# A change to a kernel

A Trainium2 kernel in Tile for eight cores. Each change is traced through the code before it is run; then its result is given, and at the end why.

## The inputs

From the reference program:

~~~python
D_MODEL = 1024
BATCH = 1
SEQ = 1024
DEPTH = 1
CHUNK = 64
HEAD_DIM = 64
SB_HEADS = 8
SB_WIDTH = SB_HEADS * HEAD_DIM
SW_Q_HEADS = 8
SW_KV_HEADS = 2
SW_GROUP = SW_Q_HEADS // SW_KV_HEADS
SW_WIDTH = SW_Q_HEADS * HEAD_DIM
SW_KV_WIDTH = SW_KV_HEADS * HEAD_DIM
WINDOW = 128
WINDOW_CHUNKS = WINDOW // CHUNK
Q_BLOCK = 128
N_BRANCH = 2
IN_WIDTH = 3 * SB_WIDTH + SW_WIDTH + 2 * SW_KV_WIDTH + N_BRANCH * D_MODEL
IN_SPLITS = (SB_WIDTH, 2 * SB_WIDTH, 3 * SB_WIDTH,
             3 * SB_WIDTH + SW_WIDTH,
             3 * SB_WIDTH + SW_WIDTH + SW_KV_WIDTH,
             3 * SB_WIDTH + SW_WIDTH + 2 * SW_KV_WIDTH,
             3 * SB_WIDTH + SW_WIDTH + 2 * SW_KV_WIDTH + D_MODEL)
PEER_HEADS = 8
PEER_NKEYS = 128
PEER_EXPERTS = PEER_NKEYS * PEER_NKEYS
PEER_QDIM = 256
PEER_HALF = PEER_QDIM // 2
PEER_TOPK = 16
PEER_BLOCK = 128
RMS_EPS = 1e-6
kernel_name = 'hybrid_sb_swa_peer_adaln_block'
_drawn_inputs = setup_float32
def setup_float32(seed: int = 0) -> dict:
    key = jax.random.key(0)
    ks = jax.random.split(key, 16)
    f32 = jnp.float32
    d = D_MODEL
    return {
        'x': jax.random.normal(ks[0], (BATCH, SEQ, d), f32),
        'c': jax.random.normal(ks[1], (BATCH, d), f32),
        'w_ada': jax.random.normal(ks[2], (DEPTH, d, 6 * d), f32) * d ** -0.5,
        'b_ada': jax.random.normal(ks[3], (DEPTH, 6 * d), f32) * 0.01,
        'norm1_g': 1.0 + 0.02 * jax.random.normal(ks[4], (DEPTH, d), f32),
        'w_in': jax.random.normal(ks[5], (DEPTH, d, IN_WIDTH), f32) * d ** -0.5,
        'sb_proj': jax.random.normal(ks[6], (DEPTH, SB_WIDTH, d), f32) * SB_WIDTH ** -0.5,
        'sw_proj': jax.random.normal(ks[7], (DEPTH, SW_WIDTH, d), f32) * SW_WIDTH ** -0.5,
        'sw_sinks': jax.random.normal(ks[8], (DEPTH, SW_Q_HEADS), f32),
        'w_out': jax.random.normal(ks[9], (DEPTH, d, d), f32) * d ** -0.5,
        'norm2_g': 1.0 + 0.02 * jax.random.normal(ks[10], (DEPTH, d), f32),
        'peer_wq': jax.random.normal(ks[11], (DEPTH, d, PEER_HEADS * PEER_QDIM), f32) * d ** -0.5,
        'peer_sub_keys': jax.random.normal(ks[12], (DEPTH, PEER_HEADS, 2, PEER_NKEYS, PEER_HALF), f32) * PEER_HALF ** -0.5,
        'peer_u': jax.random.normal(ks[13], (DEPTH, PEER_EXPERTS, d), f32) * d ** -0.5,
        'peer_v': jax.random.normal(ks[14], (DEPTH, PEER_EXPERTS, d), f32) * PEER_HEADS ** -0.5,
        'final_g': 1.0 + 0.02 * jax.random.normal(ks[15], (d,), f32),
    }
def setup_float32(seed=0):
    import zlib
    import numpy as np
    out = dict(_drawn_inputs(seed))
    spreads = {}
    factors = {'b_ada': 3.125,
     'norm1_g': 3.929,
     'sw_sinks': 187.392,
     'norm2_g': 10.487,
     'final_g': 22.541}
    for name, (base, spread) in spreads.items():
        noise = np.random.default_rng([zlib.crc32(name.encode()), seed]).standard_normal(out[name].shape)
        drawn = base * np.exp(spread * noise) if base else spread * noise
        out[name] = jnp.asarray(drawn.astype(out[name].dtype))
    for name, factor in factors.items():
        out[name] = (out[name] * factor).astype(out[name].dtype)
    return out
def setup_inputs():
    return {k: jnp.asarray(v).astype(jnp.bfloat16) for k, v in setup_float32(0).items()}
~~~

## The kernel

This version passes the check below.

~~~python
from concourse import mybir
import concourse.bass as bass
BF = mybir.dt.bfloat16
H = mybir.dt.float16
F = mybir.dt.float32
FR = mybir.dt.float32r
I32 = mybir.dt.int32
A = mybir.ActivationFunctionType
O = mybir.AluOpType
X = mybir.AxisListType.X
GROUPS = [list(range(8))]
NEG = -1.0e6
KB = 1024
CORES = ("core_a", "core_b", "hbm")
def input_shard_spec():
    return {
        "w_ada": (None, None, CORES),
        "b_ada": (None, CORES),
        "peer_u": (None, CORES, None),
        "peer_v": (None, CORES, None),
        "sw_sinks": (None, CORES),
    }
def kernel(tc, ins, outs):
    with tc.sbuf_pool(name="sb", bufs=1) as P, tc.psum_pool(name="ps", bufs=1) as PS:
        body(tc, ins, outs, P, PS)
def body(tc, ins, outs, P, PS, dbg=None, stop=None):
    nc = tc.nc
    v, s, g, pe = nc.vector, nc.scalar, nc.gpsimd, nc.tensor
    uid = [0]
    def T(shape, dt, kb, name):
        uid[0] += 1
        return P.tile(shape, dt, name=f"{name}_{uid[0]}", tag=f"{name}_{uid[0]}", offset=int(kb * KB))
    def PA(name, dt=F):
        return PS.tile([128, 1024], dt, name=name, tag="A", bufs=2)
    def PB(name, dt=F):
        return PS.tile([128, 512 if dt == F else 1024], dt, name=name, tag="B", bufs=2)
    def P1(name, tag, dt=F):
        return PS.tile([128, 512 if dt == F else 1024], dt, name=name, tag=tag, bufs=1)
    def exchange(out, in_, **kw):
        with tc.collective(replica_groups=GROUPS, shared_outs=[out], sems=1) as cc:
            (r,) = cc.sems
            inc = cc.remote_dma_broadcast_einops(out, in_, remote_sem=r, **kw)
            cc.wait_inc(r, inc, acquire=[out])
    ident = T([128, 128], BF, 168, "ident")
    identh = T([128, 128], H, 168.25, "identh")
    identf = T([128, 128], F, 168.5, "identf")
    sbmask = T([128, 128], BF, 169, "sbmask")
    swbias = T([128, 256], BF, 169.25, "swbias")
    iota_b = T([128, 128], BF, 169.75, "iota_b")
    modT = T([128, 8, 6], F, 170, "modT")
    smallv = T([128, 128], F, 170.25, "smallv")
    fg_b = T([128, 1024], BF, 170.75, "fg_b")
    g1_b = T([128, 1024], F, 172.75, "g1_b")
    E8 = T([8, 8, 128], FR, 176.75, "E8")
    x1 = T([128, 1024], F, 184.75, "x1")
    xown = T([128, 1024], BF, 188.75, "xown")
    nidx = T([128, 128], I32, 190.75, "nidx")
    payl = T([128, 50], I32, 191.25, "payl")
    gvec = T([128, 2, 8], F, 191.5, "gvec")
    pid = nc.sync.partition_id()
    kvh = pid // 4
    cvec = T([128, 8], BF, 166, "cvec")
    bada = T([1, 768], BF, 0, "bada")
    gb16 = T([8, 2, 128], BF, 1.5, "gb16")
    sink1 = T([128, 1], BF, 167.75, "sink1")
    wada = T([128, 8, 768], BF, 96, "wada")
    wb = T([128, 8, 640], BF, 128, "wb")
    nc.sync.dma_start(out=cvec[:], in_=ins["c"][0].rearrange("(p k) -> p k", k=8))
    nc.sync.dma_start(out=bada[:], in_=ins["b_ada"][:, :])
    wv = ins["w_ada"][0].rearrange("(p k) n -> p k n", k=8)
    for q in range(2):
        nc.sync.dma_start(out=wada[:, 4 * q:4 * q + 4, :], in_=wv[:, 4 * q:4 * q + 4, :])
    nc.sync.dma_start(out=gb16[:, 0, :], in_=ins["norm1_g"][0].rearrange("(k p) -> k p", p=128))
    nc.sync.dma_start(out=gb16[:, 1, :], in_=ins["norm2_g"][0].rearrange("(k p) -> k p", p=128))
    nc.sync.dma_start(out=sink1[:], in_=ins["sw_sinks"][0:1, 0:1].to_broadcast([128, 1]))
    wi = ins["w_in"][0].rearrange("(k p) n -> p k n", p=128)
    for hf in range(2):
        nc.sync.dma_start(out=xown[hf * 64:hf * 64 + 64, :], in_=ins["x"][0, bass.ds(pid * 64 + hf * 512, 64), :])
    cols = ((0, 64, pid * 64 + 1536), (64, 64, pid * 64), (128, 64, kvh * 64 + 2048), (192, 64, pid * 64 + 512),
            (256, 64, pid * 64 + 1024), (320, 64, kvh * 64 + 2176), (384, 128, pid * 128 + 2304), (512, 128, pid * 128 + 3328))
    for c0, n, src in cols[:4]:
        nc.sync.dma_start(out=wb[:, :, c0:c0 + n], in_=wi[:, :, bass.ds(src, n)])
    onesf = T([128, 128], F, 4, "onesf")
    zc = T([128, 128], F, 4.5, "zc")
    mf = T([128, 128], F, 5, "mf")
    iot = T([128, 128], F, 5.5, "iot")
    d0 = T([128, 256], F, 6, "d0")
    d1 = T([128, 256], F, 7, "d1")
    slopes = T([128, 8], F, 2.25, "slopes")
    slope = T([128, 1], F, 2.5, "slope")
    nhalf = smallv[:, 112:113]
    g.memset(nhalf, -0.5)
    g.memset(onesf[:], 1.0)
    g.affine_select(identf[:], onesf[:], pattern=[[-1, 128]], compare_op=O.is_equal, fill=0.0, base=0, channel_multiplier=1)
    v.tensor_copy(ident[:], identf[:])
    v.tensor_copy(identh[:], identf[:])
    g.memset(zc[:], 0.0)
    g.affine_select(mf[:], zc[:], pattern=[[-1, 128]], compare_op=O.is_gt, fill=NEG, base=0, channel_multiplier=1)
    v.tensor_copy(sbmask[:], mf[:])
    g.iota(iot[:], pattern=[[1, 128]], base=0, channel_multiplier=0, allow_small_or_imprecise_dtypes=True)
    v.tensor_copy(iota_b[:], iot[:])
    v.tensor_copy(E8[:], identf[0:8, 0:8].unsqueeze(2).to_broadcast([8, 8, 128]))
    for h in range(8):
        g.memset(slopes[:, h:h + 1], -8.0 * 2.0 ** (-(h + 1)))
    nc.sync.dma_start(out=slope[:], in_=slopes[:, bass.ds(pid, 1)])
    g.iota(nidx[:], pattern=[[1, 128]], base=0, channel_multiplier=0)
    off = 0
    for a in range(8):
        n = 16 // (a + 1)
        g.iota(payl[:, off:off + n], pattern=[[1, n]], base=16 * a, channel_multiplier=0)
        off += n
    g.iota(payl[:, 42:50], pattern=[[16, 8]], base=128, channel_multiplier=0)
    with tc.high_priority(offset=-300):
        g.iota(d0[:], pattern=[[-1, 256]], base=128, channel_multiplier=1, allow_small_or_imprecise_dtypes=True)
        v.tensor_scalar(d1[:], d0[:], -1.0, None, op0=O.mult)
        v.tensor_tensor(d0[:], d0[:], d1[:], O.max)
        v.tensor_scalar(d0[:], d0[:], slope[:, 0:1], None, op0=O.mult)
        v.memset(d0[0:64, 0:64], NEG)
        v.memset(d0[0:64, 192:256], NEG)
        v.memset(d0[64:128, 0:128], NEG)
        v.tensor_copy(swbias[:], d0[:])
    csf = T([128, 8], F, 166.25, "csf")
    csh = T([128, 8], H, 166.5, "csh")
    one1 = T([1, 1], H, 166.75, "one1")
    mymod = T([128, 6], F, 167, "mymod")
    s.activation(csf[:], cvec[:], A.Silu)
    v.tensor_copy(csh[:], csf[:])
    v.memset(one1[:], 1.0)
    ps_m = PB("ps_m")
    for j in range(6):
        for k in range(8):
            pe.matmul(ps_m[:, j:j + 1], wada[:, k, j * 128:(j + 1) * 128], csh[:, k:k + 1], start=(k == 0), stop=False)
        pe.matmul(ps_m[:, j:j + 1], bada[0:1, j * 128:(j + 1) * 128], one1[:], start=False, stop=True)
    v.tensor_copy(mymod[:], ps_m[:, 0:6])
    exchange(modT[:], mymod[:], repeat="R p j -> S p R j")
    mod = modT[:].rearrange("p r j -> p (r j)")
    ps_g = PB("ps_g", BF)
    for i in range(2):
        pe.transpose(ps_g[:, i * 8:i * 8 + 8], gb16[0:8, i, :], ident[0:8, 0:8])
    v.tensor_copy(gvec[:].rearrange("p a k -> p (a k)"), ps_g[:, 0:16])
    a1, a2 = smallv[:, 32:40], smallv[:, 40:48]
    v.scalar_tensor_tensor(a1, mod[:, 8:16], 1.0, gvec[:, 0, :], O.add, O.mult)
    v.scalar_tensor_tensor(a2, mod[:, 32:40], 1.0, gvec[:, 1, :], O.add, O.mult)
    ssc = smallv[:, 0:2]
    xn1 = T([128, 1024], H, 8, "xn1")
    hown = [T([128, 4, 128], H, 80 + n, "hown") for n in range(2)]
    hT = [T([128, 8, 4, 128], H, 112 + 8 * n, "hT") for n in range(2)]
    s.activation(xn1[:], xown[:], A.Square, scale=1.0 / 32.0, accum_out=ssc[:, 0:1])
    v.tensor_scalar(ssc[:, 1:2], ssc[:, 0:1], 1e-6, None, op0=O.add)
    g.tensor_tensor(ssc[:, 1:2], ssc[:, 1:2], nhalf, O.pow)
    v.tensor_scalar(xn1[:], xown[:], ssc[:, 1:2], None, op0=O.mult)
    pxs = [P1("pxa", "C", H), P1("pxb", "D", H)]
    for n in range(2):
        for k in range(4):
            b = n * 4 + k
            pe.transpose(pxs[k % 2][:, b * 128:(b + 1) * 128], xn1[:, b * 128:(b + 1) * 128], identh[:])
    for n in range(2):
        for k in range(4):
            b = n * 4 + k
            src = pxs[k % 2][:, b * 128:(b + 1) * 128]
            if k % 2 == 0:
                v.tensor_scalar(hown[n][:, k, :], src, a1[:, b:b + 1], mod[:, b:b + 1], op0=O.mult, op1=O.add)
            else:
                s.activation(hown[n][:, k, :], src, A.Identity, bias=mod[:, b:b + 1], scale=a1[:, b:b + 1])
    with tc.collective(replica_groups=GROUPS, shared_outs=[hT[0][:], hT[1][:]], sems=2) as cc:
        incs = [cc.remote_dma_broadcast_einops(hT[n][:], hown[n][:], remote_sem=cc.sems[n], repeat="R p k t -> S p R k t") for n in range(2)]
        for n in range(2):
            cc.wait_inc(cc.sems[n], incs[n], acquire=[hT[n][:]])
    E = mybir.EngineType
    ordered = dict(engines={E.PE, E.DVE, E.Activation, E.Pool})
    with tc.manual_schedule(engines={E.SP}):
        v.tensor_copy(wb[0:1, 0, 256:257], hown[1][0:1, 0, 0:1])
        for c0, n, src in cols[4:]:
            nc.sync.dma_start(out=wb[:, :, c0:c0 + n], in_=wi[:, :, bass.ds(src, n)])
        urs = []
        uv = ins["peer_u"][0].rearrange("(a p) d -> p a d", p=128)
        def uload(q):
            ur = T([128, 4, 1024], BF, (64, 72, 56, 64)[q], "ur")
            if q < 3:
                g.tensor_copy(ur[0:1, 0, 0:1], hT[1][0:1, 0, 0, 0:1])
            nc.sync.dma_start(out=ur[:], in_=uv[:, 4 * q:4 * q + 4, :])
            urs.append(ur)
        uload(0)
        projs = [T([128, 4, 1024], BF, 138, "projs"), T([128, 4, 1024], BF, 176.75, "projs")]
        wo = T([128, 8, 1024], BF, 96, "wo")
        g.tensor_copy(projs[0][0:1, 0, 0:1], hT[1][0:1, 0, 0, 0:1])
        g.tensor_copy(wo[0:1, 0, 0:1], hT[1][0:1, 0, 0, 0:1])
        uload(1)
        for i, n in enumerate(("sb_proj", "sw_proj")):
            nc.sync.dma_start(out=projs[i][:], in_=ins[n][0].rearrange("(q p) n -> p q n", p=128))
        nc.sync.dma_start(out=wo[:], in_=ins["w_out"][0].rearrange("(k p) n -> p k n", p=128))
        uload(2)
        nc.sync.dma_start(out=fg_b[:], in_=ins["final_g"][:].unsqueeze(0).to_broadcast([128, 1024]))
    row8 = T([8, 128], FR, 167.5, "row8")
    ps_t2 = PB("ps_t2")
    pe.transpose(ps_t2[0:8, 0:128], mod[:, 16:24], identf[:])
    v.tensor_copy(row8[:], ps_t2[0:8, 0:128])
    for n in range(2):
        ps_g1 = PB("ps_g1")
        for a in range(4):
            pe.matmul(ps_g1[:, a * 128:(a + 1) * 128], E8[:, 4 * n + a, :], row8[:], start=True, stop=True)
        s.mul(g1_b[:, n * 512:(n + 1) * 512], ps_g1[:], 0.5)
    qT = T([128, 1024], FR, 148, "qT")
    kT = [T([128, 1024], FR, 184.75, "kT"), T([128, 1024], FR, 152, "kT")]
    v.memset(kT[0][64:128, :].bitcast(F), 0.0)
    v.memset(kT[1][0:64, :].bitcast(F), 0.0)
    warm = smallv[:, 26:27]
    with tc.manual_schedule(**ordered):
        pps = {}
        for n in (0, 1):
            pp = PA("pp")
            for i in (1, 0):
                pps[i, n] = pp[:, i * 512:(i + 1) * 512]
        for m in range(2):
            for n in (0, 1):
                for i in (1, 0):
                    for k in range(4):
                        pe.matmul(pps[i, n].rearrange("p (a t) -> p a t", a=8), wb[:, 4 * m + k, i * 128:(i + 1) * 128],
                                  hT[m][:, :, k, 64 * n:64 * n + 64], start=(m == 0 and k == 0), stop=(m == 1 and k == 3))
        s.activation(warm, nhalf, A.Softplus)
        for n in (0, 1):
            ns = slice(n * 512, (n + 1) * 512)
            v.tensor_copy(kT[1][64:128, ns], pps[1, n][64:128])
            v.tensor_copy(kT[0][0:64, ns], pps[1, n][0:64])
            s.copy(qT[:, ns], pps[0, n])
    def zmm(j, tag="A"):
        z = PA("z") if tag == "A" else PB("z")
        W = 128 * (j + 1)
        for n in range((W + 511) // 512):
            c0, c1 = n * 512, min(W, n * 512 + 512)
            pe.matmul(z[:, c0:c1], qT[:, j * 128:(j + 1) * 128], kT[1][:, c0:c1], start=True, stop=True, skip_group_check=True)
            if c1 == W:
                pe.matmul(z[:, W - 128:W], ident[:], sbmask[:], start=False, stop=True, skip_group_check=True)
        return z, W
    sinkc = smallv[:, 48:49]
    v.tensor_copy(sinkc, sink1[:])
    mx, nm, den, es = smallv[:, 56:64], smallv[:, 64:72], smallv[:, 72:80], smallv[:, 80:88]
    pw = T([128, 8, 256], H, 0, "pw")
    pT = T([128, 8, 256], H, 4, "pT")
    vt = T([128, 8, 128], H, 156, "vt")
    gss = [T([128, 8, 2, 64], H, 158 + 2 * n, "gs") for n in range(2)]
    grs = [T([128, 8, 2, 64], H, 162 + 2 * n, "gr") for n in range(2)]
    UTs = [T([128, 12, 8, 128], BF, 32, "UT"), T([128, 4, 8, 128], BF, 56, "UT")]
    def UT(e):
        return UTs[e // 12][:, e % 12]
    Ls, zs, ats, scs = {}, {}, {}, {}
    def first(j):
        off = 8 * KB + 512 * sum(range(j + 2, 9))
        z, W = zmm(j)
        Ls[j] = T([128, W], F, off / KB, "L")
        s.activation(Ls[j][:], z[:, 0:W], A.Softplus, scale=0.125)
    def scan(j):
        L = Ls[j]
        v.tensor_tensor_scan(L[:, ::-1], L[:, ::-1], L[:, ::-1], 0.0, O.add, O.max)
    def second(j):
        zs[j] = zmm(j, "A" if j > 3 else "B")
    def wsub(j):
        z, W = zs[j]
        L = Ls[j]
        v.scalar_tensor_tensor(L[:], z[:, 0:W], 0.125, L[:], O.mult, O.subtract)
    def expw(j):
        ats[j] = T([128, 128 * (j + 1)], H, (28.25, 27.75, 27, 26, 26.25, 24.75, 23, 21)[j], "at")
        s.activation(ats[j][:], Ls[j][:], A.Exp)
    pvs = {}
    def values(hf):
        pv = PA("pv")[:, 0:512]
        for m in range(2):
            for k in range(4):
                pe.matmul(pv.rearrange("p (a t) -> p a t", a=8), wb[:, 4 * m + k, 256:384], hT[m][:, :, k, 64 * hf:64 * hf + 64], start=(m == 0 and k == 0), stop=(m == 1 and k == 3))
        vT = T([128, 512], H, 95, "vT")
        s.copy(vT[:], pv)
        return vT
    def vturn(hf, vT):
        pv = PB("pv2", H)
        for a in range(4):
            pe.transpose(pv[:, a * 128:(a + 1) * 128], vT[:, a * 128:(a + 1) * 128], identh[:])
        v.tensor_copy(vt[:, 4 * hf:4 * hf + 4, :].rearrange("p a d -> p (a d)"), pv[:, 0:512])
    def window(q):
        scw = P1("scw", "DC"[q % 2])
        sv = scw[:].rearrange("p (a n) -> p a n", n=256)
        scs[q] = sv
        for b in range(2):
            a = 2 * q + b
            qb = qT[:, a * 128:(a + 1) * 128]
            if a == 0:
                pe.matmul(sv[:, b, 0:128], qb, kT[0][:, 0:128], start=True, stop=True, skip_group_check=True)
                pe.matmul(sv[:, b, 128:256], qb, kT[0][:, 0:128], start=False, stop=True, skip_group_check=True)
            else:
                pe.matmul(sv[:, b, :], qb, kT[0][:, (a - 1) * 128:(a + 1) * 128], start=(b == 0), stop=True, skip_group_check=True)
            pe.matmul(sv[:, b, :], ident[:], swbias[:], start=False, stop=True, skip_group_check=True)
    def wmax(q):
        sv = scs[q]
        if q == 0:
            v.memset(sv[:, 0, 0:128], 8 * NEG)
        hs = slice(2 * q, 2 * q + 2)
        v.tensor_reduce(mx[:, hs], sv[:, :, :], X, O.max)
        v.tensor_scalar(mx[:, hs], mx[:, hs], 0.125, sinkc, op0=O.mult, op1=O.max)
        v.tensor_scalar(nm[:, hs], mx[:, hs], -1.0, None, op0=O.mult)
    def wes(n):
        hs = (slice(0, 4), slice(6, 8), slice(4, 6))[n]
        s.activation(es[:, hs], nm[:, hs], A.Exp, bias=sinkc, scale=1.0)
    def wexp(q):
        for b in range(2):
            a = 2 * q + b
            s.activation(pw[:, a, :], scs[q][:, b, :], A.Exp, bias=nm[:, a:a + 1], scale=0.125, accum_out=den[:, a:a + 1])
    def wnorm(hf):
        hs = slice(hf * 4, hf * 4 + 4)
        v.tensor_tensor(den[:, hs], den[:, hs], es[:, hs], O.add)
        v.reciprocal(den[:, hs], den[:, hs])
        for a in range(hf * 4, hf * 4 + 4):
            (g if hf else v).tensor_scalar(pw[:, a, :], pw[:, a, :], den[:, a:a + 1], None, op0=O.mult)
    def wturn(hf):
        pt2 = PB("pt2", H)
        for b in range(8):
            pe.transpose(pt2[:, b * 128:(b + 1) * 128], pw[:, hf * 4 + b // 2, (b % 2) * 128:(b % 2 + 1) * 128], identh[:])
        v.tensor_copy(pT[:, hf * 4:hf * 4 + 4, :].rearrange("p a n -> p (a n)"), pt2[:])
    def turn(j):
        W = 128 * (j + 1)
        pt = PB("pt", H)
        for i in range(j + 1):
            pe.transpose(pt[:, i * 128:(i + 1) * 128], ats[j][:, i * 128:(i + 1) * 128], identh[:])
        atT = T([128, W], H, (30.75, 30.25, 29.5, 28.5, 9.5, 8, 29.5, 27.5)[j], "atT")
        (v.tensor_copy if j < 4 or j in (6, 4) else s.copy)(atT[:, 0:W], pt[:, 0:W])
        return atT
    def outs_sb(j, atT, py):
        for i in range(j + 1):
            pe.matmul(py[0:64, (j % 4) * 128:(j % 4 + 1) * 128], vt[:, i, 0:64], atT[:, i * 128:(i + 1) * 128], start=(i == 0), stop=(i == j))
    def outs_sw(hf, py):
        for a in range(hf * 4, hf * 4 + 4):
            o = py[64:128, (a % 4) * 128:(a % 4 + 1) * 128]
            if a > 0:
                pe.matmul(o, vt[:, a - 1, 64:128], pT[:, a, 0:128], start=True, stop=False)
            pe.matmul(o, vt[:, a, 64:128], pT[:, a, 128:256], start=(a == 0), stop=True)
    def gates(i):
        n, j = i // 2, i % 2
        pv = PA("pvg")[:, 0:512]
        for m in range(2):
            for k in range(4):
                pe.matmul(pv.rearrange("p (a t) -> p a t", a=8), wb[:, 4 * m + k, 384 + 128 * j:512 + 128 * j],
                          hT[m][:, :, k, 64 * n:64 * n + 64], start=(m == 0 and k == 0), stop=(m == 1 and k == 3))
        return pv
    def gates2(i, pv):
        n, j = i // 2, i % 2
        s.activation(gss[n][:, :, j, :], pv.rearrange("p (a t) -> p a t", a=8), A.Tanh, scale=0.5)
    def uturn(i, tag="C", eng=None):
        pu = PB("pu", BF) if tag == "B" else P1("pu", tag, BF)
        for k in range(8):
            pe.transpose(pu[:, k * 128:(k + 1) * 128], urs[i // 4][:, i % 4, k * 128:(k + 1) * 128], ident[:])
        dst = UT(i).rearrange("p k e -> p (k e)")
        if (eng or ("v" if i % 5 in (0, 2, 4) else "s")) == "v":
            v.tensor_copy(dst, pu[:])
        else:
            s.copy(dst, pu[:])
    wqs = [T([128, 8, 1024], BF, 64, "wq"), T([128, 8, 1024], BF, 96, "wq")]
    wqv = ins["peer_wq"][0].rearrange("(k p) n -> p k n", p=128)
    h2h = T([128, 2, 8, 64], H, 146, "h2h")
    evs = [T([128, 8, 8, 64], H, 80, "every"), T([128, 8, 8, 64], H, 128, "every")]
    gS = [T([128, 16, 512], H, 112, "gS"), T([128, 16, 512], H, 80, "gS")]
    ss2 = smallv[:, 88:92]
    def ysend(hf, py):
        yT = T([128, 512], H, 95, "yT")
        s.copy(yT[:], py[:])
        ybuf = T([128, 8, 64], H, 166, "ybuf")
        with tc.collective(replica_groups=GROUPS, shared_outs=[ybuf[:], grs[hf][:]], sems=2) as cc:
            i0 = cc.remote_dma_broadcast_einops(ybuf[:], yT[:].rearrange("p (a t) -> p a t", t=64), remote_sem=cc.sems[0], rearrange="R p S t -> S p R t")
            i1 = cc.remote_dma_broadcast_einops(grs[hf][:], gss[hf][:], remote_sem=cc.sems[1], rearrange="R p S j t -> S p R j t")
            cc.wait_inc(cc.sems[0], i0, acquire=[ybuf[:]])
            cc.wait_inc(cc.sems[1], i1, acquire=[grs[hf][:]])
        return ybuf
    def merge(hf, ybuf):
        ys = T([128, 2, 4, 64], H, 167, "ys")
        for i in range(2):
            yv = ybuf[64 * i:64 * i + 64].rearrange("p (q b) t -> p b q t", b=2)
            v.tensor_copy(ys[0:64, i], yv[:, 0])
            v.tensor_copy(ys[64:128, i], yv[:, 1])
        psm = PA("psm")
        for i in range(2):
            for r in range(8):
                for q in range(4):
                    pe.matmul(psm[:, i * 512 + r * 64:i * 512 + r * 64 + 64], projs[i][:, q, r * 128:(r + 1) * 128], ys[:, i, q, :], start=(q == 0), stop=(q == 3))
        if hf == 0:
            scan(5)
            wmax(2)
        mm = [T([128, 8, 64], F, 88 + 2 * i, "mm") for i in range(2)]
        mT = T([128, 8, 64], H, 92, "mT")
        for i in range(2):
            v.scalar_tensor_tensor(mm[i][:], grs[hf][:, :, i, :], 1.0, psm[:, i * 512:(i + 1) * 512].rearrange("p (r t) -> p r t", r=8), O.add, O.mult)
        v.tensor_tensor(mT[:], mm[0][:], mm[1][:], O.add)
        if hf == 0:
            scan(4)
        return mT
    def project(hf, mT):
        hs = slice(hf * 64, hf * 64 + 64)
        xn2 = T([128, 1024], H, 93, "xn2")
        for n in range(2):
            cs = slice(n * 512, n * 512 + 512)
            po = PB("pso")
            for k in range(8):
                pe.matmul(po[hs, :], mT[:, k, :], wo[:, k, cs], start=(k == 0), stop=(k == 7))
            v.tensor_tensor(x1[hs, cs], po[hs, :], g1_b[hs, cs], O.mult)
            v.tensor_tensor(x1[hs, cs], x1[hs, cs], xown[hs, cs], O.add)
            s.activation(xn2[hs, cs], x1[hs, cs], A.Square, scale=1.0 / 32.0, accum_out=ss2[hs, n:n + 1])
        return xn2
    def norm2(hf, xn2, fill=None, *args):
        hs = slice(hf * 64, hf * 64 + 64)
        rs = ss2[hs, 3:4]
        v.tensor_scalar(rs, ss2[hs, 0:1], ss2[hs, 1:2], 1e-6, op0=O.add, op1=O.add)
        g.tensor_tensor(rs, rs, smallv[hs, 112:113], O.pow)
        if fill is not None:
            fill(*args)
        for n in range(2):
            v.tensor_scalar(xn2[hs, n * 512:n * 512 + 512], x1[hs, n * 512:n * 512 + 512], rs, None, op0=O.mult)
    def h2turn(hf, xn2, tags="CD"):
        hs = slice(hf * 64, hf * 64 + 64)
        phs = [P1("ph", tags[0], H), P1("ph", tags[1], H)] if tags != "BB" else [PB("ph", H), PB("ph", H)]
        for k in range(8):
            pe.transpose(phs[k % 2][:, k * 64:(k + 1) * 64], xn2[hs, k * 128:(k + 1) * 128], identh[hs, hs])
        for k in range(8):
            src = phs[k % 2][:, k * 64:(k + 1) * 64]
            if k % 2 == 0:
                v.tensor_scalar(h2h[:, hf, k, :], src, a2[:, k:k + 1], mod[:, 24 + k:25 + k], op0=O.mult, op1=O.add)
            else:
                s.activation(h2h[:, hf, k, :], src, A.Identity, bias=mod[:, 24 + k:25 + k], scale=a2[:, k:k + 1])
        exchange(evs[hf][:], h2h[:, hf], repeat="R p k t -> S p R k t")
    def speer(hf, e):
        pS = PA("pS")
        for b in range(2):
            o = pS[:, b * 512:(b + 1) * 512].rearrange("p (r t) -> p r t", r=8)
            for k in range(8):
                pe.matmul(o, UT(e + b)[:, k, :], evs[hf][:, :, k, :], start=(k == 0), stop=(k == 7))
        s.activation(gS[hf][:, e:e + 2, :].rearrange("p e t -> p (e t)"), pS[:], A.Gelu)
    def wqload(q, dep):
        w = wqs[q // 2][:, :, (q % 2) * 512:(q % 2 + 1) * 512]
        g.tensor_copy(w[0:1, 0, 0:1], dep)
        nc.sync.dma_start(out=w, in_=wqv[:, :, q * 512:(q + 1) * 512])
    h = {}
    with tc.manual_schedule(engines={E.PE, E.DVE, E.Activation, E.Pool, E.SP}):
        first(3)
        first(2)
        scan(3)
        first(1)
        scan(2)
        first(0)
        scan(1)
        window(1)
        first(7)
        scan(0)
        wmax(1)
        second(3)
        first(6)
        wsub(3)
        window(0)
        second(2)
        first(5)
        wsub(2)
        wmax(0)
        second(1)
        first(4)
        wsub(1)
        second(0)
        wsub(0)
        vT = values(0)
        g0 = gates(0)
        wes(0)
        expw(3)
        expw(2)
        wexp(1)
        wexp(0)
        expw(1)
        expw(0)
        scan(7)
        vturn(0, vT)
        h[3] = turn(3)
        h[2] = turn(2)
        g1 = gates(1)
        wnorm(0)
        uturn(0, "C", "s")
        h[1] = turn(1)
        h[0] = turn(0)
        wturn(0)
        py = P1("py", "D")
        outs_sb(3, h[3], py)
        outs_sb(2, h[2], py)
        outs_sb(1, h[1], py)
        outs_sb(0, h[0], py)
        outs_sw(0, py)
        gates2(0, g0)
        gates2(1, g1)
        ybuf0 = ysend(0, py)
        uload(3)
        scan(6)
        uturn(1, "C", "s")
        second(7)
        window(2)
        window(3)
        second(6)
        uturn(2, "B", "s")
        wsub(7)
        wmax(3)
        wsub(6)
        expw(7)
        wes(1)
        wexp(3)
        uturn(3, "B", "s")
        mT = merge(0, ybuf0)
        expw(6)
        wes(2)
        wexp(2)
        h[7] = turn(7)
        uturn(4, "C", "s")
        xn2 = project(0, mT)
        second(5)
        vT = values(1)
        wnorm(1)
        norm2(0, xn2, wsub, 5)
        expw(5)
        second(4)
        uturn(5, "B", "s")
        h2turn(0, xn2, "DC")
        wsub(4)
        expw(4)
        h[6] = turn(6)
        uturn(6, "B", "v")
        vturn(1, vT)
        uturn(7, "C", "s")
        h[5] = turn(5)
        uturn(8, "D", "v")
        h[4] = turn(4)
        g2 = gates(2)
        uturn(9, "C", "s")
        wturn(1)
        gates2(2, g2)
        uturn(10, "D", "v")
        g3 = gates(3)
        uturn(11, "C", "s")
        gates2(3, g3)
        py = P1("py", "D")
        outs_sb(7, h[7], py)
        outs_sb(6, h[6], py)
        outs_sb(5, h[5], py)
        outs_sb(4, h[4], py)
        outs_sw(1, py)
        ybuf1 = ysend(1, py)
        for i in range(12, 16):
            uturn(i, "CBDB"[i % 4])
        for q in range(2):
            wqload(q, evs[0][0:1, 0, 0, 0:1])
        kraw = T([128, 16, 128], BF, 24, "kraw")
        nc.sync.dma_start(out=kraw[:], in_=ins["peer_sub_keys"][0].rearrange("h q n c -> n (h q) c"))
        for e in (0, 2):
            speer(0, e)
        mT = merge(1, ybuf1)
        speer(0, 4)
        xn2 = project(1, mT)
        for q in (2, 3):
            wqload(q, xn2[64:65, 0:1])
        norm2(1, xn2)
        speer(0, 6)
        h2turn(1, xn2)
        keyT = T([128, 16, 128], FR, 148, "keyT")
        for q in range(2):
            pk = P1("pk", "CD"[q], BF)
            for i in range(8):
                pe.transpose(pk[:, i * 128:(i + 1) * 128], kraw[:, q * 8 + i, :], ident[:])
            s.copy(keyT[:, q * 8:q * 8 + 8, :].rearrange("p a b -> p (a b)"), pk[:])
    for e in (8, 10, 12, 14):
        speer(0, e)
    if stop == "x1":
        for n_, t_ in (("d_x1", x1), ("d_q", qT), ("d_k", kT), ("d_gr", gr), ("d_yb", ybuf)):
            dbg(n_, t_)
        return
    qf = T([128, 16, 128], FR, 4, "qf")
    sc = T([128, 16, 128], F, 12, "sc")
    sci = sc[:].bitcast(I32)
    sc2 = T([128, 16, 128], F, 20, "sc2")
    tv = T([128, 8, 2, 16], F, 28, "tv")
    tvf = tv[:].rearrange("p h q a -> p (h q) a")
    for q in range(4):
        pq = PB("pq")
        for i in range(4):
            hp = q * 4 + i
            for k in range(8):
                pe.matmul(pq[:, i * 128:(i + 1) * 128].rearrange("p (f t) -> p f t", f=2), wqs[hp // 8][:, k, (hp % 8) * 128:(hp % 8 + 1) * 128], h2h[:, :, k, :], start=(k == 0), stop=(k == 7))
        s.copy(qf[:, q * 4:q * 4 + 4, :].rearrange("p a b -> p (a b)"), pq[:])
        psc = P1("psc", "CD"[q % 2])
        for i in range(4):
            hp = q * 4 + i
            pe.matmul(psc[:, i * 128:(i + 1) * 128], qf[:, hp, :], keyT[:, hp, :], start=True, stop=True)
        v.scalar_tensor_tensor(
            sci[:, q * 4:q * 4 + 4, :], psc[:].bitcast(I32).rearrange("p (a b) -> p a b", a=4), -128,
            nidx[:].unsqueeze(1).to_broadcast([128, 4, 128]), O.bitwise_and, O.bitwise_or)
        for hp in range(q * 4, q * 4 + 4):
            v.max(tvf[:, hp, 0:8], sc[:, hp, :])
            v.match_replace(sc2[:, hp, :], tvf[:, hp, 0:8], sc[:, hp, :], -1e30)
            v.max(tvf[:, hp, 8:16], sc2[:, hp, :])
    ii = T([128, 256], I32, 29, "ii")
    idxf = T([128, 8, 2, 16], F, 30, "idxf")
    v.tensor_single_scalar(ii[:], tv[:].bitcast(I32).rearrange("p h q a -> p (h q a)"), 127, O.bitwise_and)
    v.tensor_copy(idxf[:].rearrange("p h q a -> p (h q a)"), ii[:])
    cand = T([128, 8, 50], F, 4, "cand")
    cand2 = T([128, 8, 50], F, 5.75, "cand2")
    off = 0
    for a in range(8):
        n = 16 // (a + 1)
        v.tensor_tensor(cand[:, :, off:off + n], tv[:, :, 0, a:a + 1].to_broadcast([128, 8, n]), tv[:, :, 1, 0:n], O.add)
        off += n
    v.tensor_tensor(cand[:, :, 42:50], tv[:, :, 0, 8:16], tv[:, :, 1, 0:1].to_broadcast([128, 8, 8]), O.add)
    candi = cand[:].bitcast(I32)
    v.scalar_tensor_tensor(candi, candi, -256, payl[:].unsqueeze(1).to_broadcast([128, 8, 50]), O.bitwise_and, O.bitwise_or)
    bv = T([128, 8, 16], F, 7.5, "bv")
    for h in range(8):
        v.max(bv[:, h, 0:8], cand[:, h, :])
        v.match_replace(cand2[:, h, :], bv[:, h, 0:8], cand[:, h, :], -1e30)
        v.max(bv[:, h, 8:16], cand2[:, h, :])
    ex = T([128, 8, 16], F, 8, "ex")
    gd = smallv[:, 96:104]
    v.tensor_tensor(ex[:], bv[:], bv[:, :, 0:1].to_broadcast([128, 8, 16]), O.subtract)
    s.activation(ex[:], ex[:], A.Exp)
    v.tensor_reduce(gd, ex[:], X, O.add)
    v.reciprocal(gd, gd)
    ijg = T([128, 3, 128], F, 10.5, "ijg")
    v.tensor_tensor(ijg[:, 2, :].rearrange("p (h k) -> p h k", h=8), ex[:], gd.unsqueeze(2).to_broadcast([128, 8, 16]), O.mult)
    bi = T([128, 2, 128], I32, 8.5, "bi")
    rk = T([128, 2, 128], F, 9.5, "rk")
    bvi = bv[:].bitcast(I32).rearrange("p h k -> p (h k)")
    v.tensor_single_scalar(bi[:, 0, :], bvi, 0xF0, O.bitwise_and)
    v.tensor_single_scalar(bi[:, 1, :], bvi, 0x0F, O.bitwise_and)
    v.tensor_copy(rk[:], bi[:])
    sel = T([128, 16, 128], BF, 12, "sel")
    for w in range(2):
        rv = rk[:, w, :].rearrange("p (h k) -> p h k", h=8)
        for a in range(16):
            v.scalar_tensor_tensor(
                sel[:, a, :].rearrange("p (h k) -> p h k", h=8), rv, float(16 * a if w == 0 else a),
                idxf[:, :, w, a:a + 1].to_broadcast([128, 8, 16]), O.is_equal, O.mult)
        v.tensor_tensor(sel[:, 0:8, :], sel[:, 0:8, :], sel[:, 8:16, :], O.add)
        v.tensor_tensor(sel[:, 0:4, :], sel[:, 0:4, :], sel[:, 4:8, :], O.add)
        v.tensor_tensor(sel[:, 0:2, :], sel[:, 0:2, :], sel[:, 2:4, :], O.add)
        v.tensor_tensor(ijg[:, w, :], sel[:, 0, :], sel[:, 1, :], O.add)
    ijgT = T([128, 3, 128], F, 166, "ijgT")
    pij = PB("pij")
    for w in range(3):
        pe.transpose(pij[:, w * 128:(w + 1) * 128], ijg[:, w, :], identf[:])
    v.tensor_copy(ijgT[:].rearrange("p a b -> p (a b)"), pij[:, 0:384])
    Vs = [T([128, 8, 1024], BF, 64, "V"), T([128, 8, 1024], BF, 96, "V")]
    vv = ins["peer_v"][0].rearrange("(a p) d -> p a d", p=128)
    for q in range(4):
        nc.sync.dma_start(out=Vs[q // 2][:, (q % 2) * 4:(q % 2) * 4 + 4, :], in_=vv[:, q * 4:q * 4 + 4, :])
    grecv = [T([128, 8, 16, 64], H, 144, "grecv"), T([128, 8, 16, 64], H, 128, "grecv")]
    for hf in range(2):
        gsend = T([128, 8, 16, 64], H, 16 * hf, "gsend")
        gsv = gsend[:].rearrange("p s i t -> p (s i) t")
        for tg in range(16):
            oa = T([128, 4, 128], H, 160 + 1 * (tg % 3), "oa")
            ob = T([128, 4, 128], H, 163 + 1 * (tg % 3), "ob")
            for u in range(4):
                t = hf * 64 + tg * 4 + u
                v.tensor_scalar(oa[:, u, :], iota_b[:], ijgT[:, 0, t:t + 1], ijgT[:, 2, t:t + 1], op0=O.is_equal, op1=O.mult)
                (g if u % 2 else v).tensor_scalar(ob[:, u, :], iota_b[:], ijgT[:, 1, t:t + 1], None, op0=O.is_equal)
            pg = PB("pg1")
            for u in range(4):
                pe.matmul(pg[:, u * 128:(u + 1) * 128], ob[:, u, :], oa[:, u, :], start=True, stop=True)
            dst = gsv[:, :, tg * 4:tg * 4 + 4].rearrange("p n t -> p t n")
            s.copy(dst, pg[:].rearrange("p (t n) -> p t n", t=4))
        if hf == 0:
            exchange(grecv[0][:], gsend[:], rearrange="R p S i t -> S p R i t")
    for e in range(0, 16, 2):
        speer(1, e)
    exchange(grecv[1][:], gsend[:], rearrange="R p S i t -> S p R i t")
    ov = outs[0][0].rearrange("(h r t) d -> h t r d", r=8, h=2)
    def weigh(hf):
        for e in range(16):
            w = gS[hf][:, e, :].rearrange("p (r t) -> p r t", r=8)
            v.tensor_tensor(w, w, grecv[hf][:, :, e, :], O.mult)
    x2s = [T([128, 1024], F, 160, "x2")] * 2
    ofs = [T([128, 1024], BF, 164, "of")] * 2
    xgs = [T([128, 1024], F, 32, "xg")] * 2
    s3 = smallv[:, 104:112]
    oalls = [T([128, 8, 1024], BF, 40, "oall")] * 2
    def produce(hf, gq):
        ysend = T([128, 8, 2, 64], H, 8 * hf + 2 * gq, "ysend")
        yr = T([128, 8, 2, 64], H, 16 + 8 * hf + 2 * gq, "yr")
        for b in range(2):
            dt = 2 * gq + b
            pV = P1("pV", "CD"[b])
            for e in range(16):
                pe.matmul(pV[:], Vs[e // 8][:, e % 8, dt * 128:(dt + 1) * 128], gS[hf][:, e, :], start=(e == 0), stop=(e == 15))
            dst = ysend[:, :, b, :]
            src = pV[:].rearrange("p (r t) -> p r t", r=8)
            if b == 0:
                v.tensor_scalar(dst, src, mod[:, 40 + dt:41 + dt], None, op0=O.mult)
            else:
                s.activation(dst, src, A.Copy, scale=mod[:, 40 + dt:41 + dt])
        exchange(yr[:], ysend[:], rearrange="R p S k t -> S p R k t")
        return yr
    def consume(hf, gq, yr):
        hs = slice(hf * 64, hf * 64 + 64)
        cs = slice(gq * 256, (gq + 1) * 256)
        x2, of, xg, oall = x2s[hf], ofs[hf], xgs[hf], oalls[hf]
        for w in (4, 2, 1):
            v.tensor_tensor(yr[:, 0:w], yr[:, 0:w], yr[:, w:2 * w], O.add)
        po = PB("po", H)
        for b in range(2):
            pe.transpose(po[hs, b * 128:(b + 1) * 128], yr[:, 0, b, :], identh[:])
        v.tensor_tensor(x2[hs, cs], po[hs, 0:256], x1[hs, cs], O.add)
        s.activation(of[hs, cs], x2[hs, cs], A.Square, scale=1.0 / 32.0, accum_out=s3[hs, gq:gq + 1])
        v.tensor_tensor(xg[hs, cs], x2[hs, cs], fg_b[hs, cs], O.mult)
        if gq == 3:
            v.tensor_reduce(s3[hs, 4:5], s3[hs, 0:4], X, O.add)
            v.tensor_scalar(s3[hs, 4:5], s3[hs, 4:5], 1e-6, None, op0=O.add)
            g.tensor_tensor(s3[hs, 4:5], s3[hs, 4:5], smallv[hs, 112:113], O.pow)
            v.tensor_scalar(of[hs, 0:640], xg[hs, 0:640], s3[hs, 4:5], None, op0=O.mult)
            s.activation(of[hs, 640:1024], xg[hs, 640:1024], A.Copy, scale=s3[hs, 4:5])
            exchange(oall[hs], of[hs, :], repeat="R p n -> S p R n")
            nc.sync.dma_start(out=ov[hf], in_=oall[hs])
    weigh(0)
    with tc.manual_schedule(**ordered):
        held = None
        for hf in range(2):
            for gq in range(4):
                yr = produce(hf, gq)
                if held is not None:
                    consume(*held)
                else:
                    weigh(1)
                held = (hf, gq, yr)
        consume(*held)
~~~

## The check

Each version is built for the chip and then run in the instruction-level simulator with its race detector on. The run must end, and the outputs must be finite and agree with the reference within bounds. A version can fail by a data race, a semaphore race, a deadlock, NaN or inf, wrong values, a read of memory that it has not written, or a refusal by the build. The simulator fills memory that was never written with NaN and refuses most reads of bytes that still belong to an earlier tile. Tile gives a tile its slot at its first write; tiles of one tag take their slots in the order in which the code first writes them, while other ready work may be reordered; a deadlock over slots is found when the kernel is built.

## Change 1, to the kernel above

~~~diff
--- before.py
+++ after.py
@@ -240,9 +240,9 @@
     vt = T([128, 8, 128], H, 156, "vt")
     gss = [T([128, 8, 2, 64], H, 158 + 2 * n, "gs") for n in range(2)]
     grs = [T([128, 8, 2, 64], H, 162 + 2 * n, "gr") for n in range(2)]
-    UTs = [T([128, 12, 8, 128], BF, 32, "UT"), T([128, 4, 8, 128], BF, 56, "UT")]
+    UTs = [T([128, 4, 8, 128], BF, 32 + 8 * n, "UT") for n in range(4)]
     def UT(e):
-        return UTs[e // 12][:, e % 12]
+        return UTs[e // 4][:, e % 4]
     Ls, zs, ats, scs = {}, {}, {}, {}
     def first(j):
         off = 8 * KB + 512 * sum(range(j + 2, 9))
@@ -310,13 +310,13 @@
         for a in range(hf * 4, hf * 4 + 4):
             (g if hf else v).tensor_scalar(pw[:, a, :], pw[:, a, :], den[:, a:a + 1], None, op0=O.mult)
     def wturn(hf):
-        pt2 = PB("pt2", H)
+        pt2 = PA("pt2", H) if hf else PB("pt2", H)
         for b in range(8):
             pe.transpose(pt2[:, b * 128:(b + 1) * 128], pw[:, hf * 4 + b // 2, (b % 2) * 128:(b % 2 + 1) * 128], identh[:])
         v.tensor_copy(pT[:, hf * 4:hf * 4 + 4, :].rearrange("p a n -> p (a n)"), pt2[:])
-    def turn(j):
+    def turn(j, tag="B"):
         W = 128 * (j + 1)
-        pt = PB("pt", H)
+        pt = PB("pt", H) if tag == "B" else PA("pt", H)
         for i in range(j + 1):
             pe.transpose(pt[:, i * 128:(i + 1) * 128], ats[j][:, i * 128:(i + 1) * 128], identh[:])
         atT = T([128, W], H, (30.75, 30.25, 29.5, 28.5, 9.5, 8, 29.5, 27.5)[j], "atT")
@@ -331,9 +331,9 @@
             if a > 0:
                 pe.matmul(o, vt[:, a - 1, 64:128], pT[:, a, 0:128], start=True, stop=False)
             pe.matmul(o, vt[:, a, 64:128], pT[:, a, 128:256], start=(a == 0), stop=True)
-    def gates(i):
+    def gates(i, tag="A"):
         n, j = i // 2, i % 2
-        pv = PA("pvg")[:, 0:512]
+        pv = PA("pvg")[:, 0:512] if tag == "A" else PB("pvg")[:]
         for m in range(2):
             for k in range(4):
                 pe.matmul(pv.rearrange("p (a t) -> p a t", a=8), wb[:, 4 * m + k, 384 + 128 * j:512 + 128 * j],
@@ -511,52 +511,54 @@
         xn2 = project(0, mT)
         second(5)
         vT = values(1)
-        wnorm(1)
         norm2(0, xn2, wsub, 5)
         expw(5)
         second(4)
-        uturn(5, "B", "s")
+        g2 = gates(2, "B")
+        wnorm(1)
         h2turn(0, xn2, "DC")
         wsub(4)
+        h[6] = turn(6, "A")
         expw(4)
-        h[6] = turn(6)
-        uturn(6, "B", "v")
+        h[5] = turn(5, "A")
+        gates2(2, g2)
         vturn(1, vT)
-        uturn(7, "C", "s")
-        h[5] = turn(5)
-        uturn(8, "D", "v")
-        h[4] = turn(4)
-        g2 = gates(2)
-        uturn(9, "C", "s")
-        wturn(1)
-        gates2(2, g2)
-        uturn(10, "D", "v")
-        g3 = gates(3)
-        uturn(11, "C", "s")
-        gates2(3, g3)
         py = P1("py", "D")
         outs_sb(7, h[7], py)
+        g3 = gates(3, "B")
         outs_sb(6, h[6], py)
+        wturn(1)
+        h[4] = turn(4, "A")
+        gates2(3, g3)
         outs_sb(5, h[5], py)
+        outs_sw(1, py)
         outs_sb(4, h[4], py)
-        outs_sw(1, py)
         ybuf1 = ysend(1, py)
-        for i in range(12, 16):
-            uturn(i, "CBDB"[i % 4])
+        uturn(5, "C", "v")
+        uturn(6, "B", "s")
+        uturn(7, "C", "v")
+        speer(0, 0)
         for q in range(2):
             wqload(q, evs[0][0:1, 0, 0, 0:1])
         kraw = T([128, 16, 128], BF, 24, "kraw")
         nc.sync.dma_start(out=kraw[:], in_=ins["peer_sub_keys"][0].rearrange("h q n c -> n (h q) c"))
-        for e in (0, 2):
-            speer(0, e)
+        uturn(8, "B", "v")
+        uturn(9, "C", "v")
+        speer(0, 2)
+        uturn(10, "B", "v")
+        uturn(11, "C", "s")
         mT = merge(1, ybuf1)
         speer(0, 4)
         xn2 = project(1, mT)
         for q in (2, 3):
             wqload(q, xn2[64:65, 0:1])
+        uturn(12, "C", "s")
+        speer(0, 6)
+        uturn(13, "D", "v")
         norm2(1, xn2)
-        speer(0, 6)
-        h2turn(1, xn2)
+        uturn(14, "C", "s")
+        h2turn(1, xn2, "DC")
+        uturn(15, "B", "s")
         keyT = T([128, 16, 128], FR, 148, "keyT")
         for q in range(2):
             pk = P1("pk", "CD"[q], BF)
~~~

### Trace

1. The hunks, in order.
 - `UTs`: two tiles (24 KiB at 32, 8 KiB at 56) become four 8 KiB tiles at 32, 40, 48 and 56. `UT(e)` indexes `e // 4`, `e % 4`.
 - `wturn(1)` uses PSUM tag A; `turn(j, tag)` may use tag A; `gates(i, tag)` may use tag B.
 - First half of the schedule: `wnorm(1)` moves behind `norm2(0, ...)` and `g2`; `turn(6)`, `turn(5)`, `turn(4)` and `wturn(1)` take A; `gates(2)` and `gates(3)` take B; `uturn(5)` to `uturn(11)` leave this stretch; `outs_sw(1)` comes before `outs_sb(4)`.
 - Second half: `uturn(5..7)` follow `ysend(1)`; `wqload(0)` and `wqload(1)` now stand before `uturn(8..15)`; those transposes are spread among `speer`, `merge`, `project` and `norm2`; `uturn(15)` comes after `h2turn(1, xn2, "DC")`.

2. UT indices. 4*8*128*2 = 8192 bytes per tile, so the four cover 32-40, 40-48, 48-56 and 56-64 KiB. e=0 gives tile 0 row 0, e=7 gives tile 1 row 3, e=15 gives tile 3 row 3. `speer` reads `UT(e + b)[:, k, :]`, the same shape. The total space is unchanged. Closed by `UTs[e // 4][:, e % 4]`.

3. Tile 3 against `urs[2]`. `T([128, 4, 1024], BF, (64, 72, 56, 64)[q], "ur")` puts q=2 at 56-64. Its readers are `uturn(8)` to `uturn(11)`. The first write of UT tile 3 is the evacuation of `uturn(12)`, after `uturn(11)` in the list. Its slot becomes free in time, so no cycle here.

4. PSUM shapes. A half-precision tile [128, 1024] in tag A is 2 KiB per partition inside a slot sized for 4 KiB; `turn(6)` needs 7*128 = 896 columns and fits. `PB("pvg")` in F is 512 columns, one bank, and `rearrange("p (a t) -> p a t", a=8)` gives 64 columns per a. Both are legal: transposes write the input dtype to PSUM, and the gate matmuls write fp32.

5. Rotation of tag A around the moved turns, with slots a and b: psm a, z5 b, pv a, z4 b, pt6 a, pt5 b, pt2 a, pt4 b. Does pt5 wait on something behind it? It needs `wsub(4)`, which stands before it on DVE and needs only z4 and L4. pt6 needs `s.copy(vT...)` from `values(1)`, already listed. pt2 needs the DVE copy of `turn(6)`; pt4 needs the Activation copy of `turn(5)`. All precede their consumers.

6. Rotation of tag B: pvg of `gates(2)`, pv2 of `vturn(1)`, pvg of `gates(3)`. The third can take the slot of the first, once `gates2(2, g2)` has freed it. That activation comes after `expw(4)` and the copy of `turn(5)`, neither of which needs `gates(3)`. Closed.

7. Outputs. `outs_sw(1, py)` before `outs_sb(4, ...)`: one writes `py[64:128]`, the other `py[0:64]`. By the Trainium skill's PSUM page the written bits are cleared per bank and 32-partition quadrant, so the two halves do not disturb each other. `outs_sw` needs `pT` from `wturn(1)` and `vt` from `vturn(1)`, both earlier. h[4] is made before `outs_sb(4, h[4], py)`.

8. UT rows before use. `speer(0, 0)` reads rows 0, 1; `speer(0, 2)` reads 2, 3; `speer(0, 4)` reads 4, 5, with row 5 from `uturn(5, "C", "v")` above it; `speer(0, 6)` reads 6, 7. Rows 8 to 15 are read only after the manual block. Closed.

9. Bytes of the query weights. `wqs[0]` is [128, 8, 1024] BF at 64: 16 KiB, 64-80. Under it lie `urs[3]` at 64-72 and `urs[1]` at 72-80. Question: are those released when `wqload(0, ...)` first writes? `wqload` begins with `g.tensor_copy(w[0:1, 0, 0:1], dep)`, a Pool instruction whose destination is byte 64 KiB of partition 0, the first element of `urs[3]`. `urs[3]` was first written by `uload(3)`, much earlier, so it owns the bytes. Its readers are `uturn(12)`, (13), (14) and (15), through `urs[i // 4]`. A tile's release depends on all its accessors, so this first write must wait for the transposes of `uturn(15)`.

10. Does Tile hold a tile for a reader listed later than the new tile's writer? `uload(3)` is listed before `uturn(1..3)`, which still read `urs[0]` at the same 64 KiB. That DMA has to wait for transposes listed below it, since otherwise they would read replaced bytes. There the waiting instruction is on SP alone, and no Pool copy accompanies it, by `if q < 3`. For `wqload` the waiting instruction is on Pool.

11. What stands behind it on Pool? The enclosing block is `tc.manual_schedule(engines={E.PE, E.DVE, E.Activation, E.Pool, E.SP})`, so the listed order is kept on Pool. After `wqload(0)` come `wqload(1)`, `wqload(2)`, `wqload(3)`, then in `norm2(1, xn2)`: `g.tensor_tensor(rs, rs, smallv[hs, 112:113], O.pow)`. This pow cannot start while the first copy waits for `uturn(15)`.

12. Does `uturn(15)` on PE need that pow? PE order at the end: `uturn(12)`, `speer(0, 6)`, `uturn(13)`, `uturn(14)`, the eight transposes of `h2turn(1, xn2, "DC")`, `uturn(15)`. The h2turn transposes read `xn2[hs, ...]`, written by DVE `v.tensor_scalar(xn2[...], x1[...], rs, None, op0=O.mult)`, which reads `rs` from the Pool pow. The transposes read the normalised values, so they wait for that DVE write.

13. The chain in full: Pool copy of `wqload(0)` waits for PE `uturn(15)`; PE `uturn(15)` is behind the `h2turn(1)` transposes; these wait for DVE's scale of xn2; that waits for the Pool pow; the pow is behind the Pool copy. It is a closed cycle. Could byte-level tracking open it, by letting the tiny copy wait only for `uturn(12)`, the one reader of row 0? The release named in step 9 is per tile and takes all accessors, and the new tile spans all of `urs[3]`. Under that rule the cycle stands.

14. In the former order `uturn(12..15)` all stood before the two `wqload` calls, so the Pool copy waited only on PE work that needed nothing later from Pool. Moving `uturn(15)` alone past `h2turn(1)` is enough to close the ring.

15. Remaining places. `wqload(2)` and `wqload(3)` write `wqs[1]` at 96-112 over `wo`, last read in `project(1, mT)`, listed before. `kraw` at 24-28 needs `ats` and `atT` tiles last read by the turns and `outs_sb`, all listed before. `gS[0]` at 112-128 needs hT released; its last reader is `gates(3, "B")`, before `speer(0, 0)`. Tag D: `uturn(13, "D", "v")` follows py, whose reader is `s.copy(yT[:], py[:])` in `ysend(1)`. Nothing further is found.

16. Weighing. The single fault is the slot cycle through Pool, present on every schedule because the order of the five engines is fixed. It involves slot release, so it appears when the kernel is built, ahead of any value or race. The forecast is a deadlock.

Verdict before the run: it deadlocks (chance of passing: 4 in 100).

### Result

The version deadlocked.

~~~text
concourse.bass_interp.DeadlockException: Deadlock detected!
Tile wq_61_395 (needed by I-1017, InstTensorCopy from kernel.py::434) is waiting for a slot of tag 'wq_61' (without tag= or offset=, a tile's tag is its name) of pool 'sb' (bufs=1); live tiles on the bytes of that tag's free slots: ur_87_612.
If tiles on the same bytes must be live at the same time, give one of them other bytes, for example with offset= or a larger ring window.
Core 0, ins I-1018, InstDMACopy from kernel.py::435 deadlocked waiting for instruction I-1017, InstTensorCopy from kernel.py::434 to complete in instruction I-1018
Core 0, ins I-1019, InstTensorCopy from kernel.py::434 deadlocked waiting for instruction I-1017, InstTensorCopy from kernel.py::434 to start in instruction I-1019
Core 0, ins I-1020, InstDMACopy from kernel.py::435 deadlocked waiting for instruction I-1019, InstTensorCopy from kernel.py::434 to complete in instruction I-1020
Core 0, ins I-1020, InstDMACopy from kernel.py::435 deadlocked waiting for instruction I-1018, InstDMACopy from kernel.py::435 to start in instruction I-1020
Core 0, ins I-1022, InstDMACopy from kernel.py::544 deadlocked waiting for instruction I-1020, InstDMACopy from kernel.py::435 to start in instruction I-1022
Core 0, ins I-1200, InstTensorCopy from kernel.py::434 deadlocked waiting for instruction I-1019, InstTensorCopy from kernel.py::434 to start in instruction I-1200
Core 0, ins I-1201, InstDMACopy from kernel.py::435 deadlocked waiting for instruction I-1022, InstDMACopy from kernel.py::544 to start in instruction I-1201
Core 0, ins I-1203, InstDMACopy from kernel.py::435 deadlocked waiting for instruction I-120
~~~

## Trying a fix

Steps 9 to 13 found it: wq_61_395 is wqs[0], ur_87_612 is urs[3], I-1017 is the Pool copy of wqload(0), and I-1018 is its DMA. The message is cut at "I-120". Listing uturn(15) before h2turn(1) opens the ring and keeps the interleaving.

~~~diff
--- before.py
+++ after.py
@@ -558,6 +558,6 @@
         norm2(1, xn2)
         uturn(14, "C", "s")
+        uturn(15, "B", "s")
         h2turn(1, xn2, "DC")
-        uturn(15, "B", "s")
         keyT = T([128, 16, 128], FR, 148, "keyT")
         for q in range(2):
~~~

All four readers of urs[3] now precede the h2turn(1) transposes on PE, and none needs the Pool pow. uturn(15) needs a B slot, which the DVE reads in project(1) free before norm2(1); its evacuation on Activation needs nothing from h2turn(1). Bytes and PSUM tags stay the same. The remaining risk is a fault in the moved turns or gates that the build stop hid, though their rotations close on recount. Chance of passing: 90 in 100.

The patched version passed the check.

The pass confirms that the listed place of `uturn(15)` closed the ring, and shows no second fault in the moved turns and gates; the patched version was not run on a chip. The swap cures the fault for the check. It gives up only the place of `uturn(15)` behind `h2turn(1, xn2, "DC")`. The pow of `norm2(1, xn2)` still stands behind a Pool copy that waits for `uturn(15)`. Listing both `wqload(0, ...)` and `wqload(1, ...)` after `uturn(15)` should also open the ring, but was not run; both write the tile `wqs[0]`, so moving the first alone would leave the second to wait in its place.

## Why change 1 failed

The deciding rule comes from the message: a tile gets its bytes only when every live tile on them is released, however few elements its first write touches. `tc.manual_schedule` then keeps each engine's listed order, so that wait holds everything behind it on Pool. The kernel before the change was protected by listing `uturn(12..15)` before both loads.

On a chip. The build stops while the instructions are being ordered, so no program exists and nothing reaches a chip.

The trace in hindsight. Steps 9 to 13 decided it, and they hold against the code and the message. Step 13 left one doubt open, whether tracking by bytes could let the one-element copy through after `uturn(12)`; the message settles it, since the whole tile waits for a slot. Step 14 named the move of `uturn(15)` as enough to close the ring, and the pass of the patched version, which changes only that place, bears this out. The pass also agrees with the PSUM rotations of steps 5 and 6 and with step 15, which found nothing further.

To carry over. When readers of an old tile move past a first write to a new tile on the same bytes, in a fixed engine order, follow the new tile's wait to the last reader, and check that neither that reader nor anything in front of it needs an instruction queued behind the waiting write.
